# Schedule adjustments in the attention phases: the last memory-attention probability evacuation, a tensor-engine warm-up, and the slots of early softmax exponentials and one transpose

A Trainium2 kernel in raw Bass, reviewed for correctness before it was run.

## The reference

~~~python
import math
import jax, jax.numpy as jnp
from jax import lax
import numpy as np
D_MODEL = 1024
BATCH = 1
SEQ = 256
DEPTH = 2
HEAD_DIM = 64
N_HEADS_DIFF = 4
N_HEADS_DIL = 6
N_HEADS_MOBA = 6
N_HEADS_MIX = N_HEADS_DIFF + N_HEADS_DIL + N_HEADS_MOBA
MIX_WIDTH = N_HEADS_MIX * HEAD_DIM
DIFF_HALF = HEAD_DIM // 2
ROPE_THETA = 500000.0
ROPE_FRACTION = 4
DILATED_PAIRS = ((128, 1), (512, 4), (2048, 16))
MOBA_BLOCK = 256
MOBA_TOPK = 3
MOBA_Q_CHUNK = 64
Q_BLOCK = 128
MEM_LEN = 256
N_HEADS_MEM = 4
MEM_WIDTH = N_HEADS_MEM * HEAD_DIM
D_FF = -(-(8 * D_MODEL) // (3 * 256)) * 256
EPS = 1e-6
kernel_name = "hymba_style_diff_dilated_moba_hybrid"
def rms_norm(x, w):
    xf = x.astype(jnp.float32)
    y = xf * lax.rsqrt(jnp.mean(xf * xf, axis=-1, keepdims=True) + EPS)
    return (y * w.astype(jnp.float32)).astype(x.dtype)
def rotary(x, positions, rot_dim):
    half = rot_dim // 2
    inv_freq = ROPE_THETA ** (-jnp.arange(half, dtype=jnp.float32) / half)
    ang = positions.astype(jnp.float32)[..., None] * inv_freq
    cos = jnp.cos(ang)[:, :, None, :]
    sin = jnp.sin(ang)[:, :, None, :]
    xr = x[..., :rot_dim].astype(jnp.float32)
    x1, x2 = xr[..., :half], xr[..., half:]
    rot = jnp.concatenate([x1 * cos - x2 * sin, x2 * cos + x1 * sin], axis=-1).astype(x.dtype)
    return jnp.concatenate([rot, x[..., rot_dim:]], axis=-1)
def diff_qk_prep(t, gain, positions):
    B, S, H, _ = t.shape
    t = t.reshape(B, S, 2 * H, DIFF_HALF)
    t = rotary(rms_norm(t, gain), positions, DIFF_HALF // ROPE_FRACTION)
    return t.reshape(B, S, H, 2, DIFF_HALF)
def diff_attention(q1, q2, k1, k2, v, lam):
    B, S, H, Dh = q1.shape
    scale = Dh ** -0.5
    key_idx = jnp.arange(S)
    def one_block(start):
        qs1 = lax.dynamic_slice_in_dim(q1, start, Q_BLOCK, axis=1)
        qs2 = lax.dynamic_slice_in_dim(q2, start, Q_BLOCK, axis=1)
        q_idx = start + jnp.arange(Q_BLOCK)
        mask = (key_idx[None, :] <= q_idx[:, None])[None, None]
        s1 = jnp.einsum('bqhd,bkhd->bhqk', qs1, k1, preferred_element_type=jnp.float32) * scale
        s2 = jnp.einsum('bqhd,bkhd->bhqk', qs2, k2, preferred_element_type=jnp.float32) * scale
        p1 = jax.nn.softmax(jnp.where(mask, s1, -jnp.inf), axis=-1)
        p2 = jax.nn.softmax(jnp.where(mask, s2, -jnp.inf), axis=-1)
        p = (p1 - lam * p2).astype(v.dtype)
        return jnp.einsum('bhqk,bkhd->bqhd', p, v)
    out = lax.map(one_block, jnp.arange(S // Q_BLOCK) * Q_BLOCK)
    return jnp.moveaxis(out, 0, 1).reshape(B, S, H, v.shape[-1])
def dilated_branch(q, k, v, window, dilation):
    B, S, H, D = q.shape
    W = window // dilation
    unit = dilation * W
    Sp = -(-S // unit) * unit
    nc = Sp // unit
    pad = Sp - S
    def to_blocks(t):
        t = jnp.pad(t, ((0, 0), (0, pad), (0, 0), (0, 0)))
        return t.reshape(B, nc, W, dilation, H, D)
    def with_prev(t):
        prev = jnp.pad(t, ((0, 0), (1, 0), (0, 0), (0, 0), (0, 0), (0, 0)))[:, :-1]
        return jnp.concatenate([prev, t], axis=2)
    qb = to_blocks(q)
    kw = with_prev(to_blocks(k))
    vw = with_prev(to_blocks(v))
    s = jnp.einsum('bcirhd,bcjrhd->bcrhij', qb, kw, preferred_element_type=jnp.float32) * (D ** -0.5)
    m_q = jnp.arange(nc)[:, None, None] * W + jnp.arange(W)[None, :, None]
    m_k = jnp.arange(nc)[:, None, None] * W + jnp.arange(2 * W)[None, None, :] - W
    delta = m_q - m_k
    valid = (delta >= 0) & (delta <= W) & (m_k >= 0)
    s = jnp.where(valid[None, :, None, None, :, :], s, -jnp.inf)
    lse = jax.nn.logsumexp(s, axis=-1)
    p = jnp.exp(s - lse[..., None]).astype(v.dtype)
    o = jnp.einsum('bcrhij,bcjrhd->bcirhd', p, vw).reshape(B, Sp, H, D)[:, :S]
    lse = jnp.transpose(lse, (0, 1, 4, 2, 3)).reshape(B, Sp, H)[:, :S]
    return o, lse
def dilated_mixture(q, k, v):
    outs, lses = [], []
    for window, dilation in DILATED_PAIRS:
        o, lse = dilated_branch(q, k, v, window, dilation)
        outs.append(o)
        lses.append(lse)
    w = jax.nn.softmax(jnp.stack(lses, axis=0), axis=0)
    o = jnp.sum(w[..., None] * jnp.stack(outs, axis=0).astype(jnp.float32), axis=0)
    return o.astype(v.dtype)
def moba_attention(q, k, v):
    B, S, H, D = q.shape
    scale = D ** -0.5
    Sp = -(-S // MOBA_BLOCK) * MOBA_BLOCK
    nblk = Sp // MOBA_BLOCK
    n_sel = min(MOBA_TOPK, nblk)
    pad = Sp - S
    kp = jnp.pad(k, ((0, 0), (0, pad), (0, 0), (0, 0)))
    vp = jnp.pad(v, ((0, 0), (0, pad), (0, 0), (0, 0)))
    kbt = kp.reshape(B, nblk, MOBA_BLOCK, H, D).transpose(0, 1, 3, 2, 4)
    vbt = vp.reshape(B, nblk, MOBA_BLOCK, H, D).transpose(0, 1, 3, 2, 4)
    k_mean = jnp.mean(kbt.astype(jnp.float32), axis=3)
    b_idx = jnp.arange(B)[:, None, None, None]
    h_idx = jnp.arange(H)[None, None, :, None]
    blk_ids = jnp.arange(nblk)
    def one_chunk(start):
        qs = lax.dynamic_slice_in_dim(q, start, MOBA_Q_CHUNK, axis=1)
        q_pos = start + jnp.arange(MOBA_Q_CHUNK)
        own = start // MOBA_BLOCK
        gate = jnp.einsum('bqhd,bnhd->bqhn', qs.astype(jnp.float32), k_mean)
        gate = jnp.where(blk_ids < own, gate, -jnp.inf)
        _, sel = lax.top_k(gate, n_sel)
        sel_valid = sel < own
        ks = kbt[b_idx, sel, h_idx]
        vs = vbt[b_idx, sel, h_idx]
        s_sel = jnp.einsum('bqhd,bqhnkd->bqhnk', qs, ks, preferred_element_type=jnp.float32) * scale
        s_sel = jnp.where(sel_valid[..., None], s_sel, -jnp.inf).reshape(B, MOBA_Q_CHUNK, H, n_sel * MOBA_BLOCK)
        k_own = lax.dynamic_slice_in_dim(kp, own * MOBA_BLOCK, MOBA_BLOCK, axis=1)
        v_own = lax.dynamic_slice_in_dim(vp, own * MOBA_BLOCK, MOBA_BLOCK, axis=1)
        own_pos = own * MOBA_BLOCK + jnp.arange(MOBA_BLOCK)
        s_own = jnp.einsum('bqhd,bkhd->bqhk', qs, k_own, preferred_element_type=jnp.float32) * scale
        s_own = jnp.where((own_pos[None, :] <= q_pos[:, None])[None, :, None, :], s_own, -jnp.inf)
        p = jax.nn.softmax(jnp.concatenate([s_sel, s_own], axis=-1), axis=-1).astype(v.dtype)
        p_sel = p[..., :n_sel * MOBA_BLOCK].reshape(B, MOBA_Q_CHUNK, H, n_sel, MOBA_BLOCK)
        p_own = p[..., n_sel * MOBA_BLOCK:]
        return (jnp.einsum('bqhnk,bqhnkd->bqhd', p_sel, vs)
                + jnp.einsum('bqhk,bkhd->bqhd', p_own, v_own))
    out = lax.map(one_chunk, jnp.arange(S // MOBA_Q_CHUNK) * MOBA_Q_CHUNK)
    return jnp.moveaxis(out, 0, 1).reshape(B, S, H, D)
def memory_cross_attention(h, mem_n, w_q, w_kv, w_o, q_gain, k_gain):
    B, S, _ = h.shape
    M = mem_n.shape[1]
    q = rms_norm((h @ w_q).reshape(B, S, N_HEADS_MEM, HEAD_DIM), q_gain)
    kv = (mem_n @ w_kv).reshape(B, M, 2, N_HEADS_MEM, HEAD_DIM)
    k = rms_norm(kv[:, :, 0], k_gain)
    v = kv[:, :, 1]
    s = jnp.einsum('bshd,bmhd->bhsm', q, k, preferred_element_type=jnp.float32) * (HEAD_DIM ** -0.5)
    p = jax.nn.softmax(s, axis=-1).astype(v.dtype)
    o = jnp.einsum('bhsm,bmhd->bshd', p, v).reshape(B, S, MEM_WIDTH)
    return o @ w_o
def swiglu(h, w_gate_up, w_down):
    gu = h @ w_gate_up
    g, u = gu[..., :D_FF], gu[..., D_FF:]
    return (jax.nn.silu(g) * u) @ w_down
def setup_inputs(seed: int = 0) -> dict:
    key = jax.random.key(seed)
    ks = iter(jax.random.split(key, 40))
    def nrm(shape, scale):
        return jax.random.normal(next(ks), shape, dtype=jnp.float32) * scale
    def gain(shape):
        return 1.0 + nrm(shape, 0.02)
    L = DEPTH
    return {
        "x": nrm((BATCH, SEQ, D_MODEL), 1.0),
        "mem": nrm((BATCH, MEM_LEN, D_MODEL), 1.0),
        "positions": jnp.broadcast_to(jnp.arange(SEQ, dtype=jnp.int32)[None, :], (BATCH, SEQ)),
        "norm_mix": gain((L, D_MODEL)),
        "w_in": nrm((L, D_MODEL, 3 * MIX_WIDTH), D_MODEL ** -0.5),
        "qn_diff": gain((L, DIFF_HALF)),
        "kn_diff": gain((L, DIFF_HALF)),
        "lambda_q1": nrm((L, DIFF_HALF), 0.1),
        "lambda_k1": nrm((L, DIFF_HALF), 0.1),
        "lambda_q2": nrm((L, DIFF_HALF), 0.1),
        "lambda_k2": nrm((L, DIFF_HALF), 0.1),
        "subln_diff": gain((L, HEAD_DIM)),
        "qn_dil": gain((L, HEAD_DIM)),
        "kn_dil": gain((L, HEAD_DIM)),
        "qn_moba": gain((L, HEAD_DIM)),
        "kn_moba": gain((L, HEAD_DIM)),
        "w_out": nrm((L, MIX_WIDTH, D_MODEL), MIX_WIDTH ** -0.5),
        "norm_cross": gain((L, D_MODEL)),
        "norm_mem": gain((L, D_MODEL)),
        "w_mq": nrm((L, D_MODEL, MEM_WIDTH), D_MODEL ** -0.5),
        "w_mkv": nrm((L, D_MODEL, 2 * MEM_WIDTH), D_MODEL ** -0.5),
        "qn_mem": gain((L, HEAD_DIM)),
        "kn_mem": gain((L, HEAD_DIM)),
        "w_mo": nrm((L, MEM_WIDTH, D_MODEL), MEM_WIDTH ** -0.5),
        "norm_ffn": gain((L, D_MODEL)),
        "w_gate_up": nrm((L, D_MODEL, 2 * D_FF), D_MODEL ** -0.5),
        "w_down": nrm((L, D_FF, D_MODEL), D_FF ** -0.5),
    }
def reference(x, mem, positions, norm_mix, w_in, qn_diff, kn_diff, lambda_q1, lambda_k1,
              lambda_q2, lambda_k2, subln_diff, qn_dil, kn_dil, qn_moba, kn_moba, w_out,
              norm_cross, norm_mem, w_mq, w_mkv, qn_mem, kn_mem, w_mo, norm_ffn,
              w_gate_up, w_down):
    B, S, _ = x.shape
    a_end = N_HEADS_DIFF
    b_end = N_HEADS_DIFF + N_HEADS_DIL
    rot = HEAD_DIM // ROPE_FRACTION
    for l in range(DEPTH):
        h = rms_norm(x, norm_mix[l])
        qkv = (h @ w_in[l]).reshape(B, S, 3, N_HEADS_MIX, HEAD_DIM)
        q, k, v = qkv[:, :, 0], qkv[:, :, 1], qkv[:, :, 2]
        lam_init = 0.8 - 0.6 * math.exp(-0.3 * l)
        lam = (jnp.exp(jnp.sum(lambda_q1[l].astype(jnp.float32) * lambda_k1[l].astype(jnp.float32)))
               - jnp.exp(jnp.sum(lambda_q2[l].astype(jnp.float32) * lambda_k2[l].astype(jnp.float32)))
               + lam_init)
        qa = diff_qk_prep(q[:, :, :a_end], qn_diff[l], positions)
        ka = diff_qk_prep(k[:, :, :a_end], kn_diff[l], positions)
        o_a = diff_attention(qa[:, :, :, 0], qa[:, :, :, 1], ka[:, :, :, 0], ka[:, :, :, 1],
                             v[:, :, :a_end], lam)
        o_a = rms_norm(o_a, subln_diff[l]) * (1.0 - lam_init)
        qb = rotary(rms_norm(q[:, :, a_end:b_end], qn_dil[l]), positions, rot)
        kb = rotary(rms_norm(k[:, :, a_end:b_end], kn_dil[l]), positions, rot)
        o_b = dilated_mixture(qb, kb, v[:, :, a_end:b_end])
        qc = rotary(rms_norm(q[:, :, b_end:], qn_moba[l]), positions, rot)
        kc = rotary(rms_norm(k[:, :, b_end:], kn_moba[l]), positions, rot)
        o_c = moba_attention(qc, kc, v[:, :, b_end:])
        mix = jnp.concatenate([o_a, o_b.astype(o_a.dtype), o_c.astype(o_a.dtype)], axis=2)
        x = x + mix.reshape(B, S, MIX_WIDTH) @ w_out[l]
        x = x + memory_cross_attention(rms_norm(x, norm_cross[l]), rms_norm(mem, norm_mem[l]),
                                       w_mq[l], w_mkv[l], w_mo[l], qn_mem[l], kn_mem[l])
        x = x + swiglu(rms_norm(x, norm_ffn[l]), w_gate_up[l], w_down[l])
    return x
_drawn_inputs = setup_inputs
def setup_inputs(seed=0):
    import zlib
    import numpy as np
    out = dict(_drawn_inputs(seed))
    spreads = {}
    factors = {'norm_mix': 2.747,
     'qn_diff': 6.413,
     'kn_diff': 6.077,
     'lambda_q1': 8.0,
     'subln_diff': 4.376,
     'qn_dil': 8.0,
     'kn_dil': 8.0,
     'qn_moba': 8.0,
     'kn_moba': 8.0,
     'norm_cross': 8.0,
     'norm_mem': 8.0,
     'qn_mem': 8.0,
     'kn_mem': 8.0,
     'norm_ffn': 2.97}
    for name, (base, spread) in spreads.items():
        noise = np.random.default_rng([zlib.crc32(name.encode()), seed]).standard_normal(out[name].shape)
        drawn = base * np.exp(spread * noise) if base else spread * noise
        out[name] = __import__('jax').numpy.asarray(drawn.astype(out[name].dtype))
    for name, factor in factors.items():
        out[name] = (out[name] * factor).astype(out[name].dtype)
    return out
~~~

## The kernel before

This version passed the check below.

Parts that the change does not touch are left out, as marked.

~~~python
import math
from contextlib import ExitStack
import numpy as np
import concourse.bass as bass
from concourse import mybir
P = 128
F32 = mybir.dt.float32
F32R = mybir.dt.float32r
I32 = mybir.dt.int32
ALU = mybir.AluOpType
ACT = mybir.ActivationFunctionType
AX_X = mybir.AxisListType.X
D = 1024
SEQ = 256
DEPTH = 2
HD = 64
HEADS = 16
DIFF, DIL, MOBA = 4, 6, 6
MEM_HEADS = 4
MEM_W = MEM_HEADS * HD
FF = 2816
EPS = 1e-6
THETA = 500000.0
T = SEQ // P
KC = D // P
HALF = KC // 2
NCHUNK = 3 * D // 512
FCH = FF // P
PAIRS = FCH // 2
RING = 3
U_QKV, U_MKV, U_OUT, U_MQ, U_MO, U_FFN = 0, 12, 14, 18, 20, 21
COLUMNS = (2, 0, 3, 1, 4, 5)
UNITS = U_FFN + 3 * PAIRS
FILLS = UNITS // RING
assert UNITS % RING == 0 and U_FFN % RING == 0
X_MIX, X_CROSS, X_FFN = range(3)
X_BUILDS = 3
G_MIX, G_MEM, G_CROSS, G_FFN = range(4)
SOFTMAXES = [(h, (h % 2) * HD + a * 32, 32) for h in range(DIFF) for a in range(2)]
SOFTMAXES += [(h, (h % 2) * HD, HD) for h in range(DIFF, HEADS)]
NS = len(SOFTMAXES)
DUOS = NS // 2
HEADS_OF = [(d,) if d < DIFF else (2 * d - DIFF, 2 * d - DIFF + 1) for d in range(DUOS)]
NEG = -1.0e30
ROT = (((2 * DIFF, 32, 4, 0, 0), (4, 64, 8, 4 * HD, 8)),
       ((2, 64, 8, 8 * HD, 8), (6, 64, 8, 10 * HD, 24)))
NROT = 40
# ... lines 48 to 52 left out
def trunk(nc, x, mem, w, gains, consts, out):
    with ExitStack() as ctx:
        def sb(name, shape, dt=F32):
            return ctx.enter_context(nc.sbuf_tensor(name, shape, dt))
        def signal(name, per_layer=1):
            return Signal(ctx.enter_context(nc.semaphore(name)), per_layer)
# ... lines 59 to 90 left out
        rs_row = qkv[:, 1, SEQ:2 * SEQ]
        m_probT = [qkv[:, 0, 512 * i:512 * i + 512] for i in range(4)]
        rope, rope_keys = (sb(n, [P, 2, 192]) for n in ("rope_queries", "rope_keys"))
        heads = qkv[:, :, 0:D]
# ... lines 95 to 139 left out
        ps = ctx.enter_context(nc.psum_tensor("ps", [P, 8, 512], F32))
# ... lines 141 to 154 left out
        s_first = [signal(f"first_weight_loaded{k}") for k in range(4)]
        s_ones = signal("ones_set")
        s_lam = signal("lambda_ready")
        s_lam_products = signal("lambda_products")
        s_cs = signal("angles_ready")
        s_sin = signal("sines_ready")
        s_memss = signal("mem_squares")
        s_memr = signal("mem_roots")
        s_out = signal("stored")
        s_rot = signal("rotary_gains_loaded")
        s_tab = signal("rotary_table_ready")
        s_mem = signal("mem_loaded")
        raw_in = [signal(f"raw_in{s}") for s in range(RING)]
        hi_done = [signal(f"hi_done{s}", FILLS) for s in range(RING)]
        lo_done = [signal(f"lo_done{s}", FILLS) for s in range(RING)]
        used = [signal(f"used{s}", FILLS) for s in range(RING)]
        summed = signal("summed", len(SUMS))
        x_new = signal("x_new", 3 * T * 2)
        ss_done = signal("ss_done", 4)
        rs_ready = signal("rs_ready", 2)
        t_ps = signal("t_ps", 4 * X_BUILDS)
        t_hi = signal("t_hi", 4 * X_BUILDS)
        t_lo = signal("t_lo", 4 * X_BUILDS)
        m_ps, m_hi, m_lo = (signal(n) for n in ("mem_transposed", "mem_hi", "mem_lo"))
        heads_ready = signal("heads_ready", 1)
        h_ps = signal("h_ps", 1)
        h_hi = signal("h_hi", 4)
        h_lo = signal("h_lo", 4)
        tile_done = signal("tile_done", NCHUNK + 1)
        proj_out = signal("proj_out", T * NCHUNK)
        mkv_out = signal("mkv_out", T)
        out0_done = signal("out0_done", 2)
        out0_added = signal("out0_added", 3)
        km_ready = signal("km_ready", 1)
        mq_sum = signal("mq_sum", 1)
        mq_out = signal("mq_out", T)
        sqr = signal("sqr", 4)
        reduced = signal("reduced", 4)
        scaled = signal("scaled", 4)
        roped = signal("roped", 2)
        roped_keys = signal("roped_keys", 2)
        qkT_ps = signal("qkT_ps", 8)
        qkT_first = signal("qkT_first", 4)
        qkT_second = signal("qkT_second", 4)
        scores = signal("scores", DUOS)
        nmax = signal("nmax", NS)
        probs = signal("probs", NS)
        combined = signal("combined", DIFF)
        divided = signal("divided", HEADS - DIFF)
        pT_ps = signal("pT_ps", HEADS)
        pT_out = signal("pT_out", HEADS)
        pv = signal("pv", HEADS)
        o_read = signal("o_read", 1)
        kmT_ps, kmT_out = signal("kmT_ps", 1), signal("kmT_out", 1)
        qmT_ps, qmT_out = signal("qmT_ps", T), signal("qmT_out", T)
        m_scores, m_max = (signal(n, 4) for n in ("m_scores", "m_max"))
        m_probs = signal("m_probs", 8)
        m_pT_act, m_pT_dve = signal("m_pT_act", 1), signal("m_pT_dve", 3)
        m_pT_ps, m_pv = (signal(n, 4) for n in ("m_pT_ps", "m_pv"))
        rz_wide, omT_ps, om_hi, om_lo = (signal(n, T) for n in ("rz_wide", "omT_ps", "om_hi", "om_lo"))
        rz_ready = signal("rz_ready", T)
        diag_ready, row_ps, row_out = (signal(n, 1) for n in ("diag_ready", "row_ps", "row_out"))
        gate_half = signal("gate_half")
        small_out = signal("small_out", FCH + 1)
        gu_done = signal("gu_done", FCH + 1)
        gate_done = signal("gate_done", FCH)
        silu_done = signal("silu_done", FCH)
        glu = signal("glu", FCH)
        act_hi = signal("act_hi", FCH)
        act_lo = signal("act_lo", FCH)
        down_even = signal("down_even", PAIRS)
        root_in = signal("root_in")
        root_out = signal("root_out")
        sub_sq, sub_var = signal("sub_squares", 1), signal("sub_variance", 1)
        km_sq, km_var = signal("key_squares", 1), signal("key_variance", 1)
        dve_chain = signal("dve_chain")
        pool_chain = signal("pool_chain")
        def rotary(part, rot, scratch):
            groups, width, half, col, at = rot
            y = qkv[:, :, part * D + col:part * D + col + groups * width]
            v = y.rearrange("p t (g w) -> p t g w", w=width)[:, :, :, 0:2 * half]
            size = T * groups * 2 * half
            m = [scratch[:, i, 0:size].rearrange("p (t g f) -> p t g f", t=T, f=2 * half) for i in range(2)]
            cos, sin = (tab[:, part, i, :, at:at + 2 * half].unsqueeze(2).to_broadcast((P, T, groups, 2 * half))
                        for i in range(2))
            lo, hi = slice(0, half), slice(half, 2 * half)
            return v, cos, sin, m, lo, hi
        def heads_of_half(part, half):
            return qkv[:, :, part * D + 512 * half:part * D + 512 * half + 512]
        def dmas_before_ffn(s, upto=U_FFN):
            return sum(1 for u in range(upto) if u % RING == s)
        per_layer_dmas = [dmas_before_ffn(s) + PAIRS * (2 if s < 2 else 1) for s in range(RING)]
        def raw_level(layer, u, pair=0):
            s = u % RING
            if u < U_FFN:
                n = dmas_before_ffn(s, u + 1)
            else:
                n = dmas_before_ffn(s) + (pair + 1) * (2 if s < 2 else 1)
            return 16 * (layer * per_layer_dmas[s] + n - (1 if s == 0 else 0))
        def fill(u, pair=0):
            return u // RING + pair
        def used_before(layer, u, pair=0):
            return used[u % RING].at(layer, fill(u, pair))
        def used_after(layer, u, pair=0):
            return used[u % RING].at(layer, fill(u, pair) + 1)
        def row_gains(layer, u):
            if not U_MKV <= u < U_OUT:
                return [(slice(0, 2048 if u // 2 != U_MQ // 2 else 4 * MEM_W), None)]
            return [(slice(512 * k, 512 * k + 512), g_rows[:, layer, G_MEM, 4 * (u - U_MKV) + k:4 * (u - U_MKV) + k + 1])
                    for k in range(4)]
        def chunk_of_x(layer, b, q, k):
            t, h = divmod(q, 2)
            norm = (G_MIX, G_CROSS, G_FFN)[b]
            return 4 * h + k, slice(t * P, (t + 1) * P), g_rows[:, layer, norm, 4 * h + k:4 * h + k + 1]
        def place_of_x(layer, b, q):
# ... lines 270 to 458 left out
        def _(act):
# ... lines 460 to 507 left out
            for layer in range(DEPTH):
# ... lines 509 to 592 left out
                for g in range(6, LAST + 1):
# ... lines 594 to 603 left out
                    for m in range(HEADS):
                        if g == T_AT[m]:
                            probT_out(m)
                    for e in range(4):
                        if g == QKT_AT[e]:
                            qkT_out(e)
                    for d in range(DUOS):
                        for b in range(2):
                            if g == S_AT[d] + EXPS_AFTER[d][b]:
                                exps(2 * d + b)
                    for e, i in enumerate(QK_CHUNKS):
# ... lines 615 to 676 left out
                act.wait_ge(m_pT_ps.sem, m_pT_ps.at(layer, 1))
                act.activation(m_probT[0], ps[:, M_PT_BANKS[0], :], ACT.Copy).then_inc(m_pT_act.sem, 1)
                queryT_out(1)
                split_hi(layer, U_MO)
# ... lines 681 to 733 left out
        def _(dve):
# ... lines 735 to 825 left out
            for layer in range(DEPTH):
# ... lines 827 to 1000 left out
                    if layer == 0 and g == MEM_ROOT_AT:
                        dve.wait_ge(s_memss.sem, 1)
                        ask_root(dve.tensor_scalar(nv[:, 0:T], mem_ss[:], 1.0 / D, EPS, ALU.mult, ALU.add))
                        take_root()
                        dve.tensor_copy(mem_r[:], ny[:, 0:T]).then_inc(s_memr.sem, 1)
                    if g == SUB_AT:
                        sub_norm()
                    for m in range(DIFF, HEADS):
                        if g == N_AT[m - DIFF]:
                            divide(m)
                    for e in range(3):
                        if g == HB_AT[e]:
                            heads_lo(e)
                    for u in range(3, DVE_LO):
                        if g == LO_AT[layer][u - 3]:
                            split_lo(layer, u)
                    for e in range(4):
                        if g == CHAIN_AT[layer][e]:
                            if e % 2:
                                norm_q(e // 2)
                            else:
                                norm_k(e // 2)
                    for n in range(3):
                        if g == 12 * (NCHUNK + 1) + 3 * n + 3:
                            add_out0(n // 2, n % 2)
                    if g == KM_AT:
                        mem_keys()
                heads_lo(3)
                def add_out(t, columns):
                    add_to_x(layer, 0, t, lambda t, c: OUT1_BANKS[t][c], columns=columns)
                def squares_of_second_tile():
                    dve.wait_ge(x_new.sem, x_new.at(layer, 4))
                    dve.tensor_tensor_reduce(sq[:, D:2 * D], xs[:, 1, :], xs[:, 1, :], 1.0, 0.0, ALU.mult, ALU.add, ss[:, 1:2])\
                       .then_inc(ss_done.sem, 1)
                def ask_q(t):
                    dve.wait_ge(ss_done.sem, ss_done.at(layer, t + 2))
                    dve.tensor_scalar(var_x[:, t:t + 1], ss[:, t:t + 1], EPS / D, EPS * EPS, ALU.mult, ALU.add)
                    dve.wait_ge(mq_out.sem, mq_out.at(layer, t + 1))
                    link(dve.tensor_tensor(om[:, t, :], qm[:, t, :], qm[:, t, :], ALU.mult))
                    link(dve.tensor_reduce(nh[:, 4 * t:4 * t + 4], om[:, t, :].rearrange("p (h d) -> p h d", d=HD), AX_X,
                                           ALU.add))
                    ask_root(dve.tensor_scalar(nv[:, 4 * t:4 * t + 4], nh[:, 4 * t:4 * t + 4], 1.0 / HD, var_x[:, t:t + 1],
                                               ALU.mult, ALU.add))
                def take_q(t):
                    take_root()
                    link(dve.tensor_scalar(qscale[:, t, :], ny[:, 4 * t:4 * t + 4], float(HD) ** -0.5, None, ALU.mult))
                def mem_max(i):
                    t, j = divmod(i, 2)
                    dve.wait_ge(m_scores.sem, m_scores.at(layer, i + 1))
                    link(dve.tensor_reduce(mx[:, j:j + 3:2, t], ps[:, i, :].rearrange("p (g n) -> p g n", g=2),
                                           AX_X, ALU.max))
                def mem_shift(i):
                    t, j = divmod(i, 2)
                    dve.scalar_tensor_tensor(nm[:, j:j + 3:2, t], mx[:, j:j + 3:2, t], -1.0,
                                             qscale[:, t, j:j + 3:2], ALU.mult, ALU.mult).then_inc(m_max.sem, 1)
                def mem_probT(i):
                    dve.wait_ge(m_pT_ps.sem, m_pT_ps.at(layer, i + 1))
                    dve.tensor_copy(m_probT[i], ps[:, M_PT_BANKS[i], :]).then_inc(m_pT_dve.sem, 1)
                def mem_rz(t):
                    dve.wait_ge(m_probs.sem, m_probs.at(layer, 4 * t + 4))
                    dve.reciprocal(rz[:, 0:MEM_HEADS, t], zs[:, 0:MEM_HEADS, t]).then_inc(rz_ready.sem, 1)
                def mem_rz_rows(t):
                    dve.wait_ge(omT_ps.sem, omT_ps.at(layer, t + 1))
                    link(dve.tensor_copy(om[:, t, :], ps[:, 2 * t, 0:SEQ]))
                def mem_hi(t):
                    dve.wait_ge(m_pv.sem, m_pv.at(layer, 2 * t + 2))
                    dve.tensor_tensor(thi[:, 4:6, t * P:(t + 1) * P],
                                      ps[:, MEM_T_BANKS[t], 0:SEQ].rearrange("p (j n) -> p j n", j=2),
                                      om[:, t, :].rearrange("p (j n) -> p j n", j=2), ALU.mult).then_inc(om_hi.sem, 1)
                def mem_scale(t):
                    heads_of_t = ps[:, MEM_T_BANKS[t], 0:SEQ]
                    link(dve.tensor_tensor(heads_of_t, heads_of_t, om[:, t, :], ALU.mult))
                def mem_lo(t):
                    dve.wait_ge(om_hi.sem, om_hi.at(layer, t + 1))
                    tok = slice(t * P, (t + 1) * P)
                    dve.tensor_tensor(tlo[:, 4:6, tok], ps[:, MEM_T_BANKS[t], 0:SEQ].rearrange("p (j n) -> p j n", j=2),
                                      thi[:, 4:6, tok].bitcast(F32), ALU.subtract).then_inc(om_lo.sem, 1)
                add_out(0, (0, 1))
                for q in range(2):
                    x_lo(layer, X_CROSS, q)
                split_lo(layer, U_MQ)
                add_out(1, (0,))
                split_lo(layer, U_MQ + 1)
                x_lo(layer, X_CROSS, 2)
                ask_q(0)
                add_out(1, (1,))
                mem_max(0)
                take_q(0)
                mem_shift(0)
                mem_max(1)
                mem_shift(1)
                x_lo(layer, X_CROSS, 3)
                squares_of_second_tile()
                ask_q(1)
                mem_rz(0)
                mem_probT(1)
                mem_max(2)
                take_q(1)
                mem_shift(2)
                mem_max(3)
                mem_shift(3)
                mem_rz_rows(0)
                mem_hi(0)
                mem_probT(2)
                mem_rz(1)
                mem_probT(3)
                mem_scale(0)
                mem_lo(0)
                mem_rz_rows(1)
                mem_hi(1)
                mem_scale(1)
                mem_lo(1)
                add_to_x(layer, 1, 0, lambda t, c: 2 * t + c)
                add_to_x(layer, 1, 1, lambda t, c: 2 * t + c, columns=(0,))
                x_lo(layer, X_FFN, FFN_ORDER[0])
# ... lines 1116 to 1194 left out
        def _(pe):
# ... lines 1196 to 1205 left out
            def products(layer, u, tiles, acc, chunks=4, k0=0, first=False, last=False, built=None, done=True, cols=512):
# ... lines 1207 to 1228 left out
                return ins
            def warm_up(n, bank=7):
                for _ in range(n):
                    pe.matmul(ps[:, bank, 0:P], ones[:], ones[:], start=True, stop=True)
            pe.wait_ge(s_ones.sem, 1)
            warm_up(WARM[0])
            pe.wait_ge(s_starter.sem, 16)
            for layer in range(DEPTH):
                build_x(layer, X_MIX, 0 if layer == 0 else 1)
                if layer == 0:
                    warm_up(WARM[1])
                def piece(u, t, part, acc, k0, first, last, sources=(thi, tlo), split=None):
                    s = u % RING
# ... lines 1242 to 1434 left out
                for g in range(LAST + 1):
# ... lines 1436 to 1459 left out
                    for m in range(HEADS):
                        if g == T_AT[m]:
                            transpose_p(m)
                    for e in range(4):
# ... lines 1464 to 1467 left out
                            build_heads(e)
                    if g < FILLERS:
                        filler(g)
                    elif g < FILLERS + 3 * len(OUT1_EARLY):
                        (c, t), part = OUT1_EARLY[(g - FILLERS) // 3], (g - FILLERS) % 3
                        out1_half(c, t, part, 0)
                for c in range(2):
                    for part in range(3):
                        ins = out1_half(c, 0, part, 1)
                    ins.then_inc(summed.sem, 1)
                pe.wait_ge(km_ready.sem, km_ready.at(layer, 1))
                for j in range(2):
                    for t in range(T):
                        a = j * SEQ + t * P
                        ins = pe.transpose(ps[:, 3, a:a + P], kvm[:, t, j * P:(j + 1) * P], ident)
                ins.then_inc(kmT_ps.sem, 1)
                for part in range(2):
                    out0_piece(1, 1, part)
                for q in range(2):
                    build_x(layer, X_CROSS, q)
                out0_piece(1, 1, 2)
                for part in range(3):
                    out1_half(0, 1, part, 1)
                def transpose_pair(src, t, bank, col, sig):
                    for j in range(2):
                        ins = pe.transpose(ps[:, bank, col + j * P:col + (j + 1) * P], src[:, t, j * P:(j + 1) * P], ident)
                    ins.then_inc(sig.sem, 1)
                def query(t, h):
                    ins = products(layer, U_MQ + h, (t,), lambda t, _: ps[:, QM_BANKS[t], 0:MEM_W], k0=4 * h,
                                   first=h == 0, last=h == 1, done=False, cols=MEM_W,
                                   built=(t_hi, t_lo, 4 * X_CROSS + 2 * t + h + 1))
                    if t == 1:
                        ins.then_inc(used[(U_MQ + h) % RING].sem, 1)
                    elif h == 1:
                        ins.then_inc(mq_sum.sem, 1)
                def mem_score(t):
                    pe.wait_ge(qmT_out.sem, qmT_out.at(layer, t + 1))
                    for i in (2 * t, 2 * t + 1):
                        base = (i % 2) * HD
                        for j in range(2):
                            ins = pe.matmul(ps[:, i, 256 * j:256 * j + 256],
                                            qmT[base:base + HD, j, t * P:(t + 1) * P], kmT[base:base + HD, j, :],
                                            start=True, stop=True)
                        ins.then_inc(m_scores.sem, 1)
                def mem_transpose_p(i):
                    if i == 2:
                        pe.wait_ge(m_pT_act.sem, m_pT_act.at(layer, 1))
                    for a in range(0, 512, P):
                        if a % 256 == 0:
                            pe.wait_ge(m_probs.sem, m_probs.at(layer, 2 * i + a // 256 + 1))
                        ins = pe.transpose(ps[:, M_PT_BANKS[i], a:a + P], prob[i][:, a:a + P], ident)
                    ins.then_inc(m_pT_ps.sem, 1)
                def mem_weigh_v_duo(t):
                    if t == 0:
                        pe.wait_ge(m_pT_act.sem, m_pT_act.at(layer, 1))
                    pe.wait_ge(m_pT_dve.sem, m_pT_dve.at(layer, 2 * t + 1))
                    for j in range(2):
                        for k in range(T):
                            for i in range(2):
                                g = 2 * j + i
                                v = kvm[:, k, MEM_W + g * HD:MEM_W + (g + 1) * HD]
                                ins = pe.matmul(ps[i * HD:(i + 1) * HD, MEM_T_BANKS[t], j * P:(j + 1) * P], v,
                                                m_probT[2 * t + i][:, 256 * j + k * P:256 * j + (k + 1) * P],
                                                start=(k == 0), stop=(k == T - 1))
                                if j == k == 1:
                                    ins.then_inc(m_pv.sem, 1)
                def mo_acc(t, c):
                    return ps[:, 2 * t + c, :]
                def output(t, columns, parts):
                    s = U_MO % RING
                    final = (1, 2)[t]
                    if t == 0:
                        pe.wait_ge(hi_done[s].sem, hi_done[s].at(layer, fill(U_MO) + 1))
                    pe.wait_ge(om_hi.sem, om_hi.at(layer, t + 1))
                    tok = slice(t * P, (t + 1) * P)
                    for c in columns:
                        for part in parts:
                            x_part, w_part = ((thi, whi), (thi, wlo), (tlo, whi))[part]
                            if t == c == 0 and part == 1:
                                pe.wait_ge(lo_done[s].sem, lo_done[s].at(layer, fill(U_MO) + 1))
                            if c == 0 and part == 2:
                                pe.wait_ge(om_lo.sem, om_lo.at(layer, t + 1))
                            for k in range(2):
                                a = k * D + 512 * c
                                ins = pe.matmul(mo_acc(t, c), x_part[:, 4 + k, tok], w_part[s][:, a:a + 512],
                                                start=part == k == 0, stop=part == final and k == 1)
                        if final not in parts:
                            continue
                        if (1, t, c) in SUMS:
                            ins.then_inc(summed.sem, 1)
                        else:
                            ins.then_inc(used[s].sem, 1)
                for part in range(3):
                    out1_half(1, 1, part, 0)
                query(0, 0)
                build_x(layer, X_CROSS, 2)
                query(0, 1)
                out1_half(1, 1, 0, 1)
                out1_half(1, 1, 1, 1, (0,))
                pe.wait_ge(mq_out.sem, mq_out.at(layer, 1))
                transpose_pair(qm, 0, MEM_T_BANKS[0], 0, qmT_ps)
                out1_half(1, 1, 1, 1, (1,))
                out1_half(1, 1, 2, 1)
                pe.wait_ge(kmT_out.sem, kmT_out.at(layer, 1))
                mem_score(0)
                build_x(layer, X_CROSS, 3)
                for h in range(2):
                    query(1, h)
                mem_transpose_p(0)
                pe.wait_ge(mq_out.sem, mq_out.at(layer, 2))
                transpose_pair(qm, 1, MEM_T_BANKS[1], 0, qmT_ps)
                mem_transpose_p(1)
                mem_score(1)
                mem_weigh_v_duo(0)
                pe.wait_ge(rz_wide.sem, rz_wide.at(layer, 1))
                transpose_pair(om, 0, 0, 0, omT_ps)
                warm_up(2, M_PT_BANKS[0])
                mem_transpose_p(2)
                output(0, (0,), (0,))
                mem_transpose_p(3)
                output(0, (1,), (0,))
                pe.wait_ge(rz_wide.sem, rz_wide.at(layer, 2))
                transpose_pair(om, 1, 2, 0, omT_ps)
                mem_weigh_v_duo(1)
                output(0, (0, 1), (2,))
                output(0, (0, 1), (1,))
                output(1, (0,), (0, 1, 2))
                build_x(layer, X_FFN, 0)
                output(1, (1,), (0,))
                build_x(layer, X_FFN, 2)
                build_x(layer, X_FFN, 1)
                output(1, (1,), (1, 2))
                def rs_of_tokens():
                    pe.wait_ge(diag_ready.sem, diag_ready.at(layer, 1))
                    pe.matmul(ps[:, 4, 0:SEQ], ones[:], rs_diag, start=True, stop=True).then_inc(row_ps.sem, 1)
                def gate_up(pair, b):
                    s = (U_FFN + b) % RING
                    pe.wait_ge(hi_done[s].sem, hi_done[s].at(layer, fill(U_FFN + b, pair) + 1))
                    if not_first(pair) or b:
                        if not_first(pair):
                            pe.wait_ge(gu_done.sem, gu_done.at(layer, pair * 2 + b - 1))
                        for j in range(2):
                            bank = 2 * b + j
                            for k in range(KC):
                                a = (2 * k + j) * P
                                pe.matmul(ps[:, bank, :], whi[s][:, a:a + P], both[:, :, k, :], start=(k == 0), stop=False)
                            if not not_first(pair) and j == 0:
                                rs_of_tokens()
                            if j == 0:
                                pe.wait_ge(lo_done[s].sem, lo_done[s].at(layer, fill(U_FFN + b, pair) + 1))
                            for k in range(KC):
                                a = (2 * k + j) * P
                                ins = pe.matmul(ps[:, bank, 0:256], wlo[s][:, a:a + P], thi[:, k, :], start=False,
                                                stop=(k == KC - 1))
                            if j == 0 and last_chunk(pair, b):
                                ins.then_inc(gate_half.sem, 1)
                        ins.then_inc(used[s].sem, 1)
                        return
                    halves = (range(0, 4), range(4, KC))
                    steps = [(part, half) for half in halves for part in range(3)]
                    for part, chunks in steps:
                        if part == 0:
                            pe.wait_ge(t_hi.sem, t_hi.at(layer, 4 * X_FFN + 2 + 2 * (chunks[0] > 0)))
                        if part == 1:
                            pe.wait_ge(lo_done[s].sem, lo_done[s].at(layer, fill(U_FFN + b, pair) + 1))
                        if part == 2:
                            pe.wait_ge(t_lo.sem, t_lo.at(layer, 4 * X_FFN + 2 + 2 * (chunks[0] > 0)))
                        w_part, x_part = ((whi, thi), (wlo, thi), (whi, tlo))[part]
                        for j in range(2):
                            apart = part == 2 and chunks[0] > 0
                            acc = ps[:, 2 * b + j, 256:512] if apart else ps[:, 2 * b + j, 0:256]
                            opens = part == 0 and chunks[0] == 0 or apart
                            for k in chunks:
                                a = (2 * k + j) * P
                                ins = pe.matmul(acc, w_part[s][:, a:a + P], x_part[:, k, :],
                                                start=opens and k == chunks[0], stop=(k == KC - 1 and part > 0))
                        if part == 0 and chunks[0] == 0:
                            build_x(layer, X_FFN, 3)
                    ins.then_inc(used[s].sem, 1)
                def down(pair, b, first=False, last=False):
                    s = (U_FFN + 2) % RING
                    if b == 0:
                        pe.wait_ge(lo_done[s].sem, lo_done[s].at(layer, fill(U_FFN + 2, pair) + 1))
                    pe.wait_ge(act_lo.sem, act_lo.at(layer, pair * 2 + b + 1))
                    for t in range(T):
                        for c in range(2):
                            a = b * D + c * 512
                            acc = ps[:, 4 + 2 * c + t, :]
                            tok = slice(t * P, (t + 1) * P)
                            if last and layer + 1 < DEPTH and t == c == 1:
                                build_x(layer + 1, X_MIX, 0)
                            pe.matmul(acc, ahi[b][:, tok], whi[s][:, a:a + 512], start=first, stop=False)
                            pe.matmul(acc, ahi[b][:, tok], wlo[s][:, a:a + 512], start=False, stop=False)
                            ins = pe.matmul(acc, alo[b][:, tok], whi[s][:, a:a + 512], start=False, stop=last)
                            if last and (2, t, c) in SUMS:
                                ins.then_inc(summed.sem, 1)
                    ins.then_inc((down_even.sem, used[s].sem)[b], 1)
                gate_up(0, 0)
                gate_up(0, 1)
                down(0, 0, first=True)
                with pe.Fori(1, PAIRS - 1) as i:
                    gate_up(i, 0)
                    down(i - 1, 1)
                    gate_up(i, 1)
                    down(i, 0)
                gate_up(PAIRS - 1, 0)
                down(PAIRS - 2, 1)
                gate_up(PAIRS - 1, 1)
                down(PAIRS - 1, 0)
                down(PAIRS - 1, 1, last=True)
FILLERS = 12 * (NCHUNK + 1) + 9
OUT1_EARLY = ((0, 0), (1, 0), (0, 1))
WARM = (8, 3)
FIRST_ORDER = (0, 2, 1, 3)
FIRST_AT = (2, 4)
FIRST_PIECES = tuple((h, t, part) for h in range(2) for t, part in ((0, 0), (0, 1), (1, 0), (0, 2), (1, 2), (1, 1)))
TABLE_AT = 14
QK_CHUNKS = (0, 1, 2, 3)
CHAIN_AT = ((14, 25, 41, 53), (14, 26, 45, 53))
LO_AT = [[6 * (u - 2) + 1 for u in range(3, U_MQ)] for _ in range(DEPTH)]
LO_AT[0][7 - 3], LO_AT[0][9 - 3], LO_AT[0][10 - 3] = 37, 46, 50
HI_AT = [[6 * (u - 2) for u in range(3, U_MQ)] for _ in range(DEPTH)]
HI_AT[0][9 - 3] = 44
QKT_DVE_AT = ((None, None, None, 71), (32, 43, None, 71))
QKT_AT = (32, 43, 64, 71)
COMBINE_AFTER = (4, 3, 4, 7)
S_AT = (45, 46, 54, 54, 66, 69, 73, 77, 82, 86)
SCORES_AT = (45, 45, 54, 54, 66, 69, 73, 77, 81, 86)
EXPS_AFTER = ((1, 2), (1, 1), (1, 2), (3, 4), (1, 2), (1, 2), (1, 2), (1, 1), (2, 2), (1, 2))
T_AT = (54, 55, 66, 69, 71, 73, 77, 77, 79, 79, 84, 84, 87, 87, 92, 92)
V_AT = (69, 69, 69, 71, 77, 77, 79, 79, 81, 81, 86, 86, 92, 92, 97, 97)
V_CHUNKS = (4, 5)
SUMS = [(0, 0, 0), (0, 0, 1), (1, 0, 0), (1, 0, 1), (1, 1, 0), (2, 0, 0), (2, 0, 1), (2, 1, 0)]
SUB_AT = 76
STORES = ((0, 0, 512), (0, 512, 1024), (1, 0, 512), (1, 512, 768), (1, 768, 1024))
MEM_AT = (19, 20, 21, 22)
MEM_SQ_AT = 40
HB_AT = (81, 81, 90)
KM_AT = 94
N_BUILD = 1
N_AT = (69, 70, 72, 74, 76, 78, 80, 80, 85, 85, 89, 90)
LAM_AT = 20
MEM_ROOT_AT = 52
LAST = max(FILLERS + 3 * len(OUT1_EARLY) - 1, V_AT[-1])
PROJ_BANKS = (6, 7, 5)
X_BANKS = {X_MIX: (0, 1, 2, 3), X_CROSS: (0, 1, 2, 3), X_FFN: (6, 7, 4, 5)}
FFN_ORDER = (0, 2, 1, 3)
MKV_BANKS = (7, 5)
MEM_BANKS = (0, 1, 2, 3)
OUT0_BANKS = (7, 5, 6, 7)
QM_BANKS = (4, 6)
MEM_T_BANKS = (5, 7)
M_PT_BANKS = (4, 0, 4, 6)
OUT1_BANKS = ((5, 4), (6, 7))
H_BANKS = (6, 4, 3, 0)
PT_BANKS = (2, 2, 2, 2, 2, 2, 2, 3, 2, 3, 2, 4, 2, 4, 2, 1)
H_CHUNKS = (0, 2, 4, 6)
QKT_BANKS = ((0, 1), (3, 4), (3, 4), (0, 1))
SCORE_BANKS = 2 * (0, 1, 3, 4) + (NS - 8) // 2 * (0, 1)
DVE_LO = U_MQ
HALF_DUO = DIFF + (8 - DIFF) // 2
def pv_place(m):
    return (3, (m % 8) * HD) if m < 12 else (0, (m - 12) * HD)
def proj_bank(i, t):
    return PROJ_BANKS[(T * i + t) % 3]
N_SMALL = 3 * HD + 4 * 32
N_TABLE = 6 * P
N_ROWS = DEPTH * 4 * KC
N_STARTER = P + N_ROWS + NROT + T
N_TURN = 2 * DEPTH * (NROT + 3)
def not_first(pair):
    return not isinstance(pair, int) or pair > 0
def last_chunk(pair, b):
    return isinstance(pair, int) and pair == PAIRS - 1 and b == 1
ROOT_STEP = 64.0 / 9.0
ROOT_SCALE = ROOT_STEP ** 6
def lam_init(layer):
    return 0.8 - 0.6 * math.exp(-0.3 * layer)
def split_two_pi():
    parts, left = [], 2.0 * math.pi
    for bits in (5, 13, 21):
        c = math.floor(left * 2.0 ** bits) / 2.0 ** bits
        parts.append(c)
        left -= c
    return parts + [left]
TWO_PI = split_two_pi()
def mask_table():
# ... lines 1755 to 1765 left out
def freq_table():
    parts = [THETA ** (-np.arange(half, dtype=np.float32) / np.float32(half)) for half in (4, 4, 8, 8, 8, 8)]
    return np.tile(np.concatenate(parts).astype(np.float32), (P, 1))
WEIGHTS = ("w_in", "w_out", "w_mq", "w_mkv", "w_mo", "w_gate_up", "w_down")
GAINS = ("norm_mix", "norm_mem", "norm_cross", "norm_ffn")
SMALL = ("subln_diff", "qn_mem", "kn_mem", "lambda_q1", "lambda_k1", "lambda_q2", "lambda_k2")
def kernel(**inputs):
# ... lines 1773 to 1776 left out
    def put(name, a):
        a = np.ascontiguousarray(a)
        arrays[f"in_{name}"] = a
        return nc.dram_tensor(f"in_{name}", a.shape, mybir.dt.from_np(a.dtype), kind="ExternalInput").ap()
# ... lines 1781 to 1783 left out
    def unrotated(kind):
        cols = []
        for n, half in zip(kinds, (4, 8, 8)):
            a = np.array(inputs[f"{kind}_{n}"])
            a[:, 0:2 * half] = 1.0
            cols.append(np.tile(a, (1, P // a.shape[1])))
# ... lines 1790 to 1797 left out
    rot = np.tile(rot.reshape(1, -1), (P, 1))
# ... lines 1799 to 1805 left out
    out = nc.dram_tensor("out", (1, SEQ, D), F32, kind="ExternalOutput").ap()
# ... lines 1807 to 1810 left out
~~~

## The change

The edit tightens two stretches of the layer. In the memory cross-attention, the last evacuation of transposed probabilities from PSUM is done in two halves, so the tensor engine can start the second tile's first pair of value products while the other half is still being copied. The two filler matmuls before `mem_transpose_p(2)` are dropped. In the self-attention schedule, the exponentials of duo 2 and the transpose of head 1 move a few slots later, so that ScalarE and TensorE do not stall on results that are not ready.

~~~diff
--- before.py
+++ after.py
@@ -208,9 +208,9 @@
         kmT_ps, kmT_out = signal("kmT_ps", 1), signal("kmT_out", 1)
         qmT_ps, qmT_out = signal("qmT_ps", T), signal("qmT_out", T)
         m_scores, m_max = (signal(n, 4) for n in ("m_scores", "m_max"))
         m_probs = signal("m_probs", 8)
-        m_pT_act, m_pT_dve = signal("m_pT_act", 1), signal("m_pT_dve", 3)
+        m_pT_act, m_pT_dve = signal("m_pT_act", 1), signal("m_pT_dve", 4)
         m_pT_ps, m_pv = (signal(n, 4) for n in ("m_pT_ps", "m_pv"))
         rz_wide, omT_ps, om_hi, om_lo = (signal(n, T) for n in ("rz_wide", "omT_ps", "om_hi", "om_lo"))
         rz_ready = signal("rz_ready", T)
         diag_ready, row_ps, row_out = (signal(n, 1) for n in ("diag_ready", "row_ps", "row_out"))
@@ -1054,9 +1054,13 @@
                     dve.scalar_tensor_tensor(nm[:, j:j + 3:2, t], mx[:, j:j + 3:2, t], -1.0,
                                              qscale[:, t, j:j + 3:2], ALU.mult, ALU.mult).then_inc(m_max.sem, 1)
                 def mem_probT(i):
                     dve.wait_ge(m_pT_ps.sem, m_pT_ps.at(layer, i + 1))
-                    dve.tensor_copy(m_probT[i], ps[:, M_PT_BANKS[i], :]).then_inc(m_pT_dve.sem, 1)
+                    if i < 3:
+                        dve.tensor_copy(m_probT[i], ps[:, M_PT_BANKS[i], :]).then_inc(m_pT_dve.sem, 1)
+                        return
+                    dve.tensor_copy(m_probT[i][:, 0:256], ps[:, M_PT_BANKS[i], 0:256]).then_inc(m_pT_dve.sem, 1)
+                    dve.tensor_copy(m_probT[i][:, 256:512], ps[:, M_PT_BANKS[i], 256:512]).then_inc(m_pT_dve.sem, 1)
                 def mem_rz(t):
                     dve.wait_ge(m_probs.sem, m_probs.at(layer, 4 * t + 4))
                     dve.reciprocal(rz[:, 0:MEM_HEADS, t], zs[:, 0:MEM_HEADS, t]).then_inc(rz_ready.sem, 1)
                 def mem_rz_rows(t):
@@ -1521,8 +1525,10 @@
                     if t == 0:
                         pe.wait_ge(m_pT_act.sem, m_pT_act.at(layer, 1))
                     pe.wait_ge(m_pT_dve.sem, m_pT_dve.at(layer, 2 * t + 1))
                     for j in range(2):
+                        if t == j == 1:
+                            pe.wait_ge(m_pT_dve.sem, m_pT_dve.at(layer, 4))
                         for k in range(T):
                             for i in range(2):
                                 g = 2 * j + i
                                 v = kvm[:, k, MEM_W + g * HD:MEM_W + (g + 1) * HD]
@@ -1580,9 +1586,8 @@
                 mem_score(1)
                 mem_weigh_v_duo(0)
                 pe.wait_ge(rz_wide.sem, rz_wide.at(layer, 1))
                 transpose_pair(om, 0, 0, 0, omT_ps)
-                warm_up(2, M_PT_BANKS[0])
                 mem_transpose_p(2)
                 output(0, (0,), (0,))
                 mem_transpose_p(3)
                 output(0, (1,), (0,))
@@ -1692,10 +1697,10 @@
 QKT_AT = (32, 43, 64, 71)
 COMBINE_AFTER = (4, 3, 4, 7)
 S_AT = (45, 46, 54, 54, 66, 69, 73, 77, 82, 86)
 SCORES_AT = (45, 45, 54, 54, 66, 69, 73, 77, 81, 86)
-EXPS_AFTER = ((1, 2), (1, 1), (1, 2), (3, 4), (1, 2), (1, 2), (1, 2), (1, 1), (2, 2), (1, 2))
-T_AT = (54, 55, 66, 69, 71, 73, 77, 77, 79, 79, 84, 84, 87, 87, 92, 92)
+EXPS_AFTER = ((1, 2), (1, 1), (3, 3), (3, 4), (1, 2), (1, 2), (1, 2), (1, 1), (2, 2), (1, 2))
+T_AT = (54, 57, 66, 69, 71, 73, 77, 77, 79, 79, 84, 84, 87, 87, 92, 92)
 V_AT = (69, 69, 69, 71, 77, 77, 79, 79, 81, 81, 86, 86, 92, 92, 97, 97)
 V_CHUNKS = (4, 5)
 SUMS = [(0, 0, 0), (0, 0, 1), (1, 0, 0), (1, 0, 1), (1, 1, 0), (2, 0, 0), (2, 0, 1), (2, 1, 0)]
 SUB_AT = 76
~~~

## The check

The check is the build for the chip, then a run in the instruction-level simulator with its race detector on. The run must end, and the outputs must be finite and agree with the reference within bounds. The ways it can end:

A. it passes
B. a data race: two accesses to the same memory (SBUF, PSUM or DRAM) that nothing orders, a PSUM bank conflict among them
C. a semaphore race: a wait that different increments can meet, or an increment or clear that is not ordered with a wait and can change what the wait sees
D. deadlock or hang: instructions wait on each other for ever, whether the build finds the cycle, the simulator stops, or the run times out
E. NaN or inf turns up in an output or on the way
F. wrong values: finite, but they differ from the reference by more than the check allows
G. a read of memory that was never written or still holds another tile's data, or an access out of bounds
H. the build refuses the kernel: no space, an operand or instruction that the hardware rules do not allow, or a check of the builder such as low-precision accumulation
I. the chip stops the program with an error

## The review, before the run

**Counts on `m_pT_dve` (the riskiest edit).** VectorE calls `mem_probT(1)`, `mem_probT(2)` and `mem_probT(3)` once per layer. They now add 1 + 1 + 2 = 4, and the declaration is `signal("m_pT_dve", 4)`. Layer 1 therefore starts from 4, as it should. In `mem_weigh_v_duo`, t=0 waits for 1, which is copy 1. For t=1, `2 * t + 1` is 3: copies 1 and 2 and the first half of copy 3. The added wait for 4 covers the second half. Only VectorE increments the semaphore, in program order, so no other increment can satisfy a wait.

**Which columns each wait covers.** The t=1 products read `m_probT[2 + i][:, 256*j + k*P : ...]`. With j=0 and k in {0, 1} that is columns 0:256, the first half. With j=1 it is 256:512. The new wait sits in the j loop before the k and i loops, so every j=1 read follows it. `m_probT[2]` is complete at count 2.

**PSUM banks during the new overlap.** VectorE may still read bank 6 (`M_PT_BANKS[3]`) while TensorE writes bank 7 (`MEM_T_BANKS[1]`). The Trainium skill's PSUM page makes bank × quadrant the collision unit, so these do not meet. The next bank 6 write shown is `build_x(layer, X_FFN, 0)`. It comes later in PE order, after the wait for 4. Bank 7 was released earlier through `qmT_out`, which `mem_score(1)` waits for.

**Accumulation groups.** In bank 7, j=0 closes before j=1 opens. The two i outputs lie on partitions 0–63 and 64–127. This structure is unchanged.

**Removed warm-up.** It wrote `ones` products to bank 4, and nothing read them. `mem_transpose_p(2)` overwrites all 512 columns there. ScalarE's read of bank 4 is ordered by `m_pT_act`, waited for in both `mem_weigh_v_duo(0)` and `mem_transpose_p(2)`. The neighbouring bank 0 hazard is closed too: `output(0, ...)` waits for `om_hi`, which VectorE raises after `mem_rz_rows(0)` has read that bank.

**ScalarE order after the slot changes.**
- The old slots were `probT_out(1)` and `exps(4)` at 55, `exps(5)` at 56, `exps(6)` at 57 and `exps(7)` at 58.
- At g=57 the order is now `probT_out(1)`, `exps(4)`, `exps(5)`, `exps(6)`, because the `T_AT` loop precedes the exps loop and d runs upward. `exps(7)` stays at 58.
- The order 4, 5, 6, 7 is preserved, so the counts on `probs` mean the same.

**Probability buffers.** The schedule fits four rotating buffers. `exps(4)` would then reuse head 0's (transpose at 54). `exps(6)` would reuse head 1's, whose transpose is now at 57. ScalarE passes `probT_out(1)` before that exponential, so that exponential comes after the transpose.

**Deadlock.**
- `transpose_p(1)` at 57 needs combine 1, whose slot by `COMBINE_AFTER` is 46 + 3 = 49.
- They need nothing from `exps(4)` or `exps(5)`.
- Combine 2, at 54 + 4 = 58, needs `exps(5)` at 57, so the dependence still points forward.
- The score banks of duo 2 (0 and 1) are next written at slot 66, when duo 4 is scored. `transpose_p(2)` also comes at 66.

**Shapes and numerics.** Both half copies are `[128, 256]` fp32 from PSUM to SBUF with matching slices. The arithmetic is unchanged, and every element is still written before it is read.

**Least trusted place.** This is the elided code around the slot loops and any unseen wait on `m_pT_dve`. A wait for 3 meaning "all copied" would now be early. Anything on PE after `mem_weigh_v_duo(1)` is covered by the wait for 4. No other engine has a visible reason to wait on this signal.

Chances: A 93%, B 3%, C 1%, D 2%, E 0%, F 0.5%, G 0.3%, H 0.2%, I 0%.

Forecast: A.

## The result

The version passed the check.

## An earlier try

An earlier version of this change failed with a data race:

~~~text
PsumBankConflict: PSUM bank conflict (core 0): DVE READ(ps) and the earlier PE WRITE(ps) both use PSUM bank 6, partitions 0-31, and nothing orders them: the earlier instruction is PE instruction #743 and engine DVE is only synchronized with PE instructions through #741. Two engines may not access one 2048-byte PSUM bank within the same 32-partition quadrant at the same time, reads included and whether or not their bytes overlap (here partitions 0-127 on PE and 0-127 on DVE): the bank is one single-ported RAM per partition and the hardware does not arbitrate. On trn2 the NEFF runs to completion and NRT reports TRAINIUM_NC_ERROR_TYPE_PSUM_COLLISION (NRT_EXEC_COMPLETED_WITH_ERR, code 1004), a colliding read can return corrupted data and a colliding Activation or DVE write is mostly dropped; measured for every pairing of a PE write, an Activation read or write and a DVE read or write in one block, clean across quadrants and across banks. Order the two with a semaphore wait, or put them on different banks. (neuron-cc's scheduler fences such pairs, in a pass concourse does not run; Tile serializes the accesses to each PSUM bank.)
[cut]
~~~

From that version to this one:

~~~diff
--- before.py
+++ after.py
@@ -204,19 +204,19 @@
         pT_ps = signal("pT_ps", HEADS)
         pT_out = signal("pT_out", HEADS)
         pv = signal("pv", HEADS)
         o_read = signal("o_read", 1)
         kmT_ps, kmT_out = signal("kmT_ps", 1), signal("kmT_out", 1)
         qmT_ps, qmT_out = signal("qmT_ps", T), signal("qmT_out", T)
         m_scores, m_max = (signal(n, 4) for n in ("m_scores", "m_max"))
         m_probs = signal("m_probs", 8)
         m_pT_act, m_pT_dve = signal("m_pT_act", 1), signal("m_pT_dve", 4)
-        m_pT_ps, m_pv = signal("m_pT_ps", 5), signal("m_pv", 4)
+        m_pT_ps, m_pv = (signal(n, 4) for n in ("m_pT_ps", "m_pv"))
         rz_wide, omT_ps, om_hi, om_lo = (signal(n, T) for n in ("rz_wide", "omT_ps", "om_hi", "om_lo"))
         rz_ready = signal("rz_ready", T)
         diag_ready, row_ps, row_out = (signal(n, 1) for n in ("diag_ready", "row_ps", "row_out"))
         gate_half = signal("gate_half")
         small_out = signal("small_out", FCH + 1)
         gu_done = signal("gu_done", FCH + 1)
         gate_done = signal("gate_done", FCH)
         silu_done = signal("silu_done", FCH)
         glu = signal("glu", FCH)
@@ -1053,19 +1053,18 @@
                     t, j = divmod(i, 2)
                     dve.scalar_tensor_tensor(nm[:, j:j + 3:2, t], mx[:, j:j + 3:2, t], -1.0,
                                              qscale[:, t, j:j + 3:2], ALU.mult, ALU.mult).then_inc(m_max.sem, 1)
                 def mem_probT(i):
                     dve.wait_ge(m_pT_ps.sem, m_pT_ps.at(layer, i + 1))
                     if i < 3:
                         dve.tensor_copy(m_probT[i], ps[:, M_PT_BANKS[i], :]).then_inc(m_pT_dve.sem, 1)
                         return
                     dve.tensor_copy(m_probT[i][:, 0:256], ps[:, M_PT_BANKS[i], 0:256]).then_inc(m_pT_dve.sem, 1)
-                    dve.wait_ge(m_pT_ps.sem, m_pT_ps.at(layer, 5))
                     dve.tensor_copy(m_probT[i][:, 256:512], ps[:, M_PT_BANKS[i], 256:512]).then_inc(m_pT_dve.sem, 1)
                 def mem_rz(t):
                     dve.wait_ge(m_probs.sem, m_probs.at(layer, 4 * t + 4))
                     dve.reciprocal(rz[:, 0:MEM_HEADS, t], zs[:, 0:MEM_HEADS, t]).then_inc(rz_ready.sem, 1)
                 def mem_rz_rows(t):
                     dve.wait_ge(omT_ps.sem, omT_ps.at(layer, t + 1))
                     link(dve.tensor_copy(om[:, t, :], ps[:, 2 * t, 0:SEQ]))
                 def mem_hi(t):
                     dve.wait_ge(m_pv.sem, m_pv.at(layer, 2 * t + 2))
@@ -1515,20 +1514,18 @@
                                             start=True, stop=True)
                         ins.then_inc(m_scores.sem, 1)
                 def mem_transpose_p(i):
                     if i == 2:
                         pe.wait_ge(m_pT_act.sem, m_pT_act.at(layer, 1))
                     for a in range(0, 512, P):
                         if a % 256 == 0:
                             pe.wait_ge(m_probs.sem, m_probs.at(layer, 2 * i + a // 256 + 1))
                         ins = pe.transpose(ps[:, M_PT_BANKS[i], a:a + P], prob[i][:, a:a + P], ident)
-                        if i == 3 and a == P:
-                            ins.then_inc(m_pT_ps.sem, 1)
                     ins.then_inc(m_pT_ps.sem, 1)
                 def mem_weigh_v_duo(t):
                     if t == 0:
                         pe.wait_ge(m_pT_act.sem, m_pT_act.at(layer, 1))
                     pe.wait_ge(m_pT_dve.sem, m_pT_dve.at(layer, 2 * t + 1))
                     for j in range(2):
                         if t == j == 1:
                             pe.wait_ge(m_pT_dve.sem, m_pT_dve.at(layer, 4))
                         for k in range(T):
~~~

## Which parts matter

Each of these was run through the same check:

- the change without its part at lines 212 to 212 (from `m_pT_act, m_pT_dve = signal("m_pT_act", 1), signal("m_pT_dve", 3)`) of the kernel before: failed with a data race ("RaceCondition: Single-core race (core 0) / READ(qkv) without proper synchronization with prior op WRITE(qkv) which is DVE instruction #773, but this READ is only synchronized with DVE instructions through #765. / Prior Instruction I-2455 : DVE TensorCopy wait:S[m_pT_ps]>=6 out=[dt.float32@qkv_set+512:[[6144, 128], [1, 512]]] in=[dt.float32@ps_set:[[4096, 128], [1, 512]]]  update:S[m_pT_dve]++1")
- the change without its part at lines 1058 to 1058 (from `dve.tensor_copy(m_probT[i], ps[:, M_PT_BANKS[i], :]).then_inc(m_pT_dve`) of the kernel before: deadlocked ("DeadlockException: Deadlock detected! / simulate(): machine quiescent with 36 timeline(s) still parked — deadlock: /   core 0 I-151: parked on SemWait { wait: SyncWait { sync_type: semaphore, id: 130, ant_name: Some("hi_done2"), wait_mode: sem_ge_reg, wait_value: None, wait_reg: Some("SP_tmp_124") }, receive_overhead_ns: 0 }")
- the change without its part at lines 1525 to 1525 (from `for k in range(T):`) of the kernel before: failed with a data race ("RaceCondition: Single-core race (core 0) / READ(qkv) without proper synchronization with prior op WRITE(qkv) which is DVE instruction #311, but this READ is only synchronized with DVE instructions through #310. / Prior Instruction I-1866 : DVE TensorCopy out=[dt.float32@qkv_set+1792:[[6144, 128], [1, 256]]] in=[dt.float32@ps_set+3328:[[4096, 128], [1, 256]]]  update:S[m_pT_dve]++1")

## Why

**Readiness of the last copy's source.** `mem_probT(3)` opens with `dve.wait_ge(m_pT_ps.sem, m_pT_ps.at(layer, i + 1))`, a wait for the fourth increment of the layer. `mem_transpose_p` makes one increment per call, after its loop over `a`. Both half copies therefore start only when all four transposes into bank 6 are done.

The earlier try shows how narrow this is. It also incremented `m_pT_ps` after the second transpose of `mem_transpose_p(3)`, so the same wait was met halfway. VectorE then read columns 0:256 of bank 6 while TensorE could still be writing columns 256:512. The tool refused it: the earlier write was PE #743, and VectorE was synchronized only through #741, two PE instructions short. Different columns did not help, since the unit is bank and 32-partition quadrant. The passing version splits only the copy out of PSUM and leaves the hand-over into it whole.

**Readiness of each half in SBUF.** For t=1, `m_pT_dve.at(layer, 2 * t + 1)` waits for 3: copies 1 and 2 and the first half of copy 3. The j=0 products read columns 0:256 of `m_probT[2]` and `m_probT[3]`, which that covers. The j=1 products read 256:512 and need the added wait for 4.

Without that wait, the run raced on `qkv_set+1792`. That is 1536 for `m_probT[3]` plus 256, so exactly the second half. The source `ps_set+3328` is 6·512 + 256, column 256 of bank 6. The race was one instruction wide: #311 against #310.

**Count per layer.** VectorE now makes 1 + 1 + 2 = 4 increments per layer, and the signal is declared with 4. With 3 left in place, the layer 1 wait in `mem_weigh_v_duo(0)` would be for 3 + 1 = 4, which layer 0 has already reached. The run shows this: the unsynchronized write waits for `m_pT_ps>=6`, which is 4 + 2 and so the layer 1 `mem_probT(1)`. It writes `qkv_set+512`, which is `m_probT[1]`.

**The reverse slip.** With the copy kept whole, only 3 increments come in layer 0 and the wait for 4 has no producer. In PE order that wait stands in `mem_weigh_v_duo(1)`, ahead of the `m_pv` increments for t=1. In VectorE order the last increment, in `mem_probT(3)`, precedes `mem_hi(1)`, which waits for those `m_pv` increments. TensorE waits for an increment nobody will make, and VectorE then waits for TensorE. The run deadlocked. The printed line names an SP wait on `hi_done2`; TensorE's own parked wait is read from the code, not from that line.

**Overlap on the banks.** While the second half is copied from bank 6, the j=0 products write bank 7. The `build_x(layer, X_FFN, …)` calls come later in PE order, after the wait for 4.

**The other edits.** The dropped `warm_up` wrote bank 4, which `mem_transpose_p(2)` overwrites in full. In the new slots ScalarE reaches `probT_out(1)`, `exps(4)`, `exps(5)` and `exps(6)` at g=57 and `exps(7)` at 58. The numerical order is unchanged, so the counts on `probs` keep their meaning. Combine 2 stays due at 54 + 4 = 58, if `COMBINE_AFTER` counts from `S_AT`; the loop that uses it is left out.

**Not settled.** The warm-up removal and the two schedule lists were not run apart from the rest. They are known only to pass this check together with it. The waits inside `exps`, `probT_out`, `transpose_p` and the filler lie in lines left out.

## On a chip

The pass does not say whether the new order is faster: the Trainium skill's TensorE page says the array clock follows recent activity, so dropping filler matmuls could matter for speed, and no timing is shown. Bank conflicts are a hazard on the chip too; the tool message shows that the simulator checks those by ordering.

## The review in hindsight

The forecast was right. The deciding steps were the count "1 + 1 + 2 = 4" against the declared 4, and the match of the wait for 3 to columns 0:256 and the wait for 4 to 256:512. The three runs with a part left out confirm each of them.

There is a real gap. Under "PSUM banks during the new overlap" the review set bank 6 against bank 7 and looked for the next write to bank 6, but never at the writes just before: the four transposes of `mem_transpose_p(3)`. That is where the earlier try broke. The lines that close it are the single `ins.then_inc(m_pT_ps.sem, 1)` after the loop and the wait for `i + 1` before both copies.

The claim that pieces 55 and 56 "continue chunk 4, tile 1 with weights already used by tile 0" was stated as fact, though the filler's body is left out, and it is wrong: they are parts 1 and 2 of chunk 4, tile 0, in the second weight half.

## What to carry to other kernels

When one copy is split so that a consumer can start early, recount the increments per layer, the declared level, and every wait whose number used to mean "all done". A declared level that is too small can let a later layer's wait pass on old increments; a wait for a count that is never reached hangs. For each part of a split copy out of a PSUM bank, check that it is ordered with every TensorE write into the same bank and quadrants, the writes just before it as well as the next ones, because a bank conflict does not depend on columns. When the SBUF side is handed over in pieces, check that each consumer's wait counts the increment of every piece it reads.
